# A change to a kernel

A Trainium2 kernel in Tile for eight cores. Each change is traced through the code before it is run; then its result is given, and at the end why.

## The inputs

From the reference program:

~~~python
D_MODEL = 2048
BATCH = 1
SEQ = 256
DEPTH = 1
ATT_HEADS = 8
ATT_QK_DIM = 128
ATT_V_DIM = 2 * ATT_QK_DIM
ATT_WIDTH = ATT_HEADS * ATT_V_DIM
ATT_Q_WIDTH = ATT_HEADS * 2 * ATT_QK_DIM
Q_BLOCK = 128
SSM_HEADS = 32
SSM_HEAD_DIM = 64
SSM_WIDTH = SSM_HEADS * SSM_HEAD_DIM
SSM_GROUPS = 4
SSM_STATE = 128
SSM_CONV = 4
SSM_CHUNK = 128
SSM_CONV_DIM = SSM_WIDTH + 2 * SSM_GROUPS * SSM_STATE
MIX_WIDTH = ATT_WIDTH + SSM_WIDTH
IN_WIDTH = 2 * ATT_Q_WIDTH + ATT_WIDTH + SSM_WIDTH + SSM_CONV_DIM + SSM_HEADS
D_FF = -(-8 * D_MODEL // (3 * 256)) * 256
RMS_EPS = 1e-6
SUB_EPS = 1e-5
kernel_name = "hymba_diffattn_ssd_hybrid_block"
_first_inputs = setup_float32
_narrow_inputs = setup_float32
~~~

The reference program's inputs, by name, type and shape, before any split over the cores:

~~~text
x: bfloat16 [1, 256, 2048]
norm_mix_w: bfloat16 [1, 2048]
w_in: bfloat16 [1, 2048, 11296]
lambda_q1: bfloat16 [1, 128]
lambda_k1: bfloat16 [1, 128]
lambda_q2: bfloat16 [1, 128]
lambda_k2: bfloat16 [1, 128]
subln_w: bfloat16 [1, 256]
conv_w: bfloat16 [1, 4, 3072]
conv_b: bfloat16 [1, 3072]
dt_bias: bfloat16 [1, 32]
a_log: bfloat16 [1, 32]
d_skip: bfloat16 [1, 32]
ssm_norm_w: bfloat16 [1, 2048]
w_out: bfloat16 [1, 4096, 2048]
norm_ffn_w: bfloat16 [1, 2048]
w_gate: bfloat16 [1, 2048, 5632]
w_up: bfloat16 [1, 2048, 5632]
w_down: bfloat16 [1, 5632, 2048]
norm_final_w: bfloat16 [2048]
~~~

## The kernel

This version passes the check below.

~~~python
from contextlib import ExitStack
import numpy as np
import ml_dtypes
import concourse.bass as bass
from concourse import mybir
F32 = mybir.dt.float32
BF16 = mybir.dt.bfloat16
ALU = mybir.AluOpType
AF = mybir.ActivationFunctionType
AX = mybir.AxisListType
ALL = ("core_a", "core_b", "hbm")
G8 = [list(range(8))]
def input_shard_spec():
    return {
        "w_out": (None, None, ALL),
        "w_gate": (None, None, ALL),
        "w_up": (None, None, ALL),
        "w_down": (None, None, ALL),
        "dt_bias": (None, ALL),
        "a_log": (None, ALL),
        "d_skip": (None, ALL),
        "ssm_norm_w": (None, ALL),
        "norm_ffn_w": (None, ALL),
        "norm_final_w": (ALL,),
    }
def _constants():
    p = np.arange(128)
    ident = np.eye(128, dtype=np.float32)
    tri = (p[:, None] <= p[None, :]).astype(np.float32)
    gt = (p[:, None] > p[None, :]).astype(np.float32)
    k = np.arange(256)
    d0 = k[None, :128] - p[:, None]
    d1 = k[None, :] - (128 + p[:, None])
    dist = np.concatenate([d0, d1], 1).astype(np.float32)
    dist[dist > 0] = -1.0e30
    return np.concatenate([ident, tri, gt, dist], 1).astype(ml_dtypes.bfloat16)
def kernel(tc, ins, outs):
    nc = tc.nc
    V, A, P, T, S = nc.vector, nc.scalar, nc.gpsimd, nc.tensor, nc.sync
    x = ins["x"]
    w_in = ins["w_in"]
    out = outs[0]
    cst_d = nc.inline_tensor(_constants(), name="cst")
    sl_d = nc.inline_tensor((2.0 ** -np.arange(1, 9)).astype(np.float32)[:, None], name="slopes")
    pid = nc.partition_id()
    grp = pid // 2
    with (
        tc.sbuf_pool(name="wt", bufs=1) as wp,
        tc.sbuf_pool(name="cst", bufs=1) as cp,
        tc.sbuf_pool(name="xch", bufs=1) as xp,
        tc.psum_pool(name="ps", bufs=1) as pp,
        ExitStack() as late_stack,
    ):
        early_stack = ExitStack()
        ap = early_stack.enter_context(tc.sbuf_pool(name="early", bufs=1))
        def after(a, b):
            tc.add_manual_dep(a.ins, b.ins.name, mybir.DependencyInfo(mybir.DependencyClass.NoSync, mybir.DependencyReason.DATA), reason="issue order")
            return a
        NLE, SILU = "natural_log_exp_and_others", "silu_and_others"
        def rl(nm):
            return ap.tile([128, 4, 128], BF16, tag="rl", bufs=8, name=nm)
        def f1(nm):
            return ap.tile([128, 256], F32, tag="f1", bufs=8, name=nm)
        def ps(shape, tag, bufs, dt=F32):
            return pp.tile(shape, dt, tag=tag, bufs=bufs, name=tag)
        def packed(pool, shape, nm, n=256):
            t = pool.tile(shape, mybir.dt.int32, name=nm)
            h = n // 2
            if len(shape) == 2:
                return t, t[:, 0:h].bitcast(BF16), t[:, h:shape[-1]].bitcast(F32)
            return t, t[:, :, 0:h].bitcast(BF16), t[:, :, h:shape[-1]].bitcast(F32)
        A.preload_act_table_set(NLE)
        prow1 = cp.tile([16, 128], BF16, name="prow1")
        A.dma_start(out=prow1[:], in_=ins["norm_mix_w"][0, :].rearrange("(k p) -> k p", p=128))
        cst = cp.tile([128, 768], BF16, name="cst")
        A.dma_start(out=cst[:, 0:128], in_=cst_d[:, 0:128])
        ident, tri, gtb, dist = cst[:, 0:128], cst[:, 128:256], cst[:, 256:384], cst[:, 384:768]
        xa = wp.tile([128, 2, 2048], BF16, tag="win", bufs=7, name="xa")
        w_q = wp.tile([128, 16, 256], BF16, tag="win", bufs=7, name="w_q")
        def load_x(e, cq):
            e.dma_start(out=xa[:, :, cq * 512:(cq + 1) * 512], in_=x[0, :, cq * 512:(cq + 1) * 512].rearrange("(t p) c -> p t c", p=128))
        def load_q(q):
            S.dma_start(out=w_q[:, 4 * q:4 * q + 4, :], in_=w_in[0, q * 512:(q + 1) * 512, bass.ds(pid * 256, 256)].rearrange("(k p) c -> p k c", p=128))
        load_x(S, 0)
        load_x(A, 1)
        load_q(0)
        load_x(S, 2)
        load_q(1)
        load_x(S, 3)
        load_q(2)
        load_q(3)
        prow2 = cp.tile([19, 128], BF16, name="prow2")
        conv_w, conv_b = ins["conv_w"], ins["conv_b"]
        slope = cp.tile([128, 1], F32, name="slope")
        P.dma_start(out=slope[:], in_=sl_d[bass.ds(pid, 1), :].to_broadcast([128, 1]))
        par = pid % 2
        bcoff = par * 512 + grp * 128
        coff = [2048 + bcoff, pid * 256, pid * 256 + 128]
        for j in range(3):
            P.dma_start(out=prow2[4 * j:4 * j + 4, :], in_=conv_w[0, :, bass.ds(coff[j], 128)])
        P.dma_start(out=prow2[12:13, :], in_=conv_b[:, bass.ds(coff[0], 128)])
        P.dma_start(out=prow2[13:15, :], in_=conv_b[0, bass.ds(coff[1], 256)].rearrange("(k p) -> k p", p=128))
        for i, nm in enumerate(["lambda_q1", "lambda_k1", "lambda_q2", "lambda_k2"]):
            P.dma_start(out=prow2[15 + i:16 + i, :], in_=ins[nm][:, :])
        wq_hist = []
        lim = [560000]
        def wdma(out, in_):
            ins_ = S.dma_start(out=out, in_=in_)
            n = 1
            for d in out.shape:
                n *= d
            tot, k = n, len(wq_hist)
            while k > 0 and (tot + wq_hist[k - 1][1] <= lim[0] or k > len(wq_hist) - 1):
                k -= 1
                tot += wq_hist[k][1]
            if k > 0:
                tc.add_manual_dep(ins_.ins, wq_hist[k - 1][0].ins.name,
                                  mybir.DependencyInfo(mybir.DependencyClass.Sync, mybir.DependencyReason.DATA), reason="pace weight loads")
            wq_hist.append((ins_, n))
            return ins_
        def wload(name, segs, parts=4):
            n = sum(c for _, c in segs)
            t = wp.tile([128, 16, n], BF16, tag="win", bufs=7, name=name)
            kk = 16 // parts
            for q in range(parts):
                o = 0
                for off, c in segs:
                    wdma(t[:, q * kk:(q + 1) * kk, o:o + c],
                         w_in[0, q * kk * 128:(q + 1) * kk * 128, bass.ds(off, c)].rearrange("(k p) c -> p k c", p=128))
                    o += c
            return t
        wdt = wp.tile([128, 16, 4], BF16, name="wdt")
        S.dma_start(out=wdt[:], in_=w_in[0, :, bass.ds(11264 + pid * 4, 4)].rearrange("(k p) c -> p k c", p=128))
        dtp = cp.tile([128, 12], BF16, name="dtp")
        for i, nm in enumerate(["dt_bias", "a_log", "d_skip"]):
            S.dma_start(out=dtp[:, 4 * i:4 * i + 4], in_=ins[nm][0, :].partition_broadcast(128))
        w_k = wload("w_k", [(2048 + pid * 256, 256)])
        S.dma_start(out=cst[:, 128:768], in_=cst_d[:, 128:768])
        w_bc = wload("w_bc", [(10240 + bcoff, 128)])
        w_v = wload("w_v", [(4096 + pid * 256, 256)])
        prow3 = cp.tile([6, 128], BF16, name="prow3")
        for i, nm in enumerate(["ssm_norm_w", "subln_w", "norm_ffn_w"]):
            S.dma_start(out=prow3[2 * i:2 * i + 2, :], in_=ins[nm][0, :].rearrange("(k p) -> k p", p=128))
        w_xs = wload("w_xs", [(8192 + pid * 256, 256)])
        w_z = wload("w_z", [(6144 + pid * 256, 256)])
        xres = cp.tile([128, 2, 256], BF16, name="xres")
        wdma(xres[:], x[0, :, bass.ds(pid * 256, 256)].rearrange("(t p) c -> p t c", p=128))
        wo = wp.tile([128, 32, 256], BF16, name="wo")
        for q in range(8):
            wdma(wo[:, 4 * q:4 * q + 4, :], ins["w_out"][0, q * 512:(q + 1) * 512, :].rearrange("(k p) c -> p k c", p=128))
        wga = [wp.tile([128, 4, 768], BF16, name=f"wga{q}") for q in range(4)]
        wgb = [wp.tile([128, 4, 640], BF16, name=f"wgb{q}") for q in range(4)]
        late_w = []
        def wlater(out, in_):
            late_w.append(lambda: wdma(out, in_))
        def wnext(n, gate=None):
            for i in range(n):
                d = late_w.pop(0)()
                if i == 0 and gate is not None:
                    tc.add_manual_dep(d.ins, gate.ins.name, mybir.DependencyInfo(mybir.DependencyClass.Sync, mybir.DependencyReason.DATA),
                                      reason="weights behind the exchange")
        for tl, c0, cn in ((wga, 0, 384), (wgb, 384, 320)):
            for q in range(4):
                for h in range(2):
                    for a, nm in enumerate(["w_gate", "w_up"]):
                        wlater(tl[q][:, 2 * h:2 * h + 2, a * cn:(a + 1) * cn],
                             ins[nm][0, q * 512 + h * 256:q * 512 + h * 256 + 256, c0:c0 + cn].rearrange("(k p) c -> p k c", p=128))
        mine_s0 = xp.tile([128, 256], BF16, name="mine_s0")
        every_s0 = xp.tile([128, 8, 256], BF16, name="every_s0")
        mine_s1 = [xp.tile([128, 128], BF16, name=f"mine_s1{t}") for t in range(2)]
        every_s1 = [xp.tile([128, 8, 128], BF16, name=f"every_s1{t}") for t in range(2)]
        mine_q = [xp.tile([128, 1], mybir.dt.int32, name=f"mine_q{t}") for t in range(2)]
        every_q = [xp.tile([128, 8, 1], mybir.dt.int32, name=f"every_q{t}") for t in range(2)]
        mine_a = [xp.tile([128, 256], BF16, name=f"mine_a{t}") for t in range(2)]
        every_a = [xp.tile([128, 8, 256], BF16, name=f"every_a{t}") for t in range(2)]
        sems = []
        def bcast(cc, dst, src):
            sem = sems.pop(0)
            if len(src.shape) == 3:
                src_ap, dst_ap = src[:].rearrange("p a f -> p (a f)"), dst[:].rearrange("p r a f -> p r (a f)")
            else:
                src_ap, dst_ap = src[:], dst[:, :, :]
            inc = cc.remote_dma_broadcast_einops(dst_ap, src_ap, remote_sem=sem, repeat="R p f -> S p R f")
            cc.wait_inc(sem, inc, acquire=[dst_ap])
        mine_bc = xp.tile([128, 256], BF16, name="mine_bc")
        every_bc = xp.tile([128, 8, 256], BF16, name="every_bc")
        cc_stack = ExitStack()
        cc = cc_stack.enter_context(tc.collective(replica_groups=G8, shared_outs=[t[:] for t in (every_bc, every_s0, *every_s1, *every_q, *every_a)], sems=8))
        sems.extend(cc.sems)
        onesf = cp.tile([128, 128], F32, name="onesf")
        V.memset(onesf[:], 1.0)
        onesb = cp.tile([128, 128], BF16, name="onesb")
        V.memset(onesb[:], 1.0)
        eps6 = cp.tile([128, 1], F32, name="eps6")
        V.memset(eps6[:], 1e-6)
        eps5 = cp.tile([128, 1], F32, name="eps5")
        V.memset(eps5[:], 1e-5)
        mhalf = cp.tile([128, 8], F32, name="mhalf")
        V.memset(mhalf[:], -0.5)
        upx = ap.tile([128, 3, 260], BF16, name="upx")
        V.memset(upx[:, :, 0:4], 0.0)
        identf = cp.tile([128, 128], F32, name="identf")
        wrm = ap.tile([128, 512], BF16, tag="rl", bufs=8, name="wrm")
        V.memset(wrm[:], 0.0)
        xT = ap.tile([128, 16, 256], BF16, name="xT")
        nmwf = cp.tile([128, 16], F32, name="nmwf")
        ssq = ap.tile([128, 2, 4], F32, name="ssq")
        ssx = ap.tile([128, 2], F32, name="ssx")
        def rsqrt_act(name, src, n, scale, eps):
            l = ap.tile([128, n], F32, name=name + "_l")
            r = ap.tile([128, n], F32, name=name)
            A.activation(out=l[:], in_=src, func=AF.Ln, scale=scale, bias=eps[:])
            return r, A.activation(out=r[:], in_=l[:], func=AF.Exp, scale=-0.5)
        def rsqrt_pow(name, src, n, scale, eps):
            l = ap.tile([128, n], F32, name=name + "_l")
            r = ap.tile([128, n], F32, name=name)
            V.tensor_scalar(out=l[:], in0=src, scalar1=scale, scalar2=eps, op0=ALU.mult, op1=ALU.add)
            P.tensor_tensor(out=r[:], in0=l[:], in1=mhalf[:, 0:n], op=ALU.pow)
            return r
        def bcast_rstd(name, rn, ts, r):
            pb = ps([128, 128 * len(ts)], "tp", 2)
            for i, t in enumerate(ts):
                dg = ap.tile([128, 128], F32, name=f"{name}_dg{t}")
                V.tensor_scalar(out=dg[:], in0=identf[:], scalar1=rn[:, i:i + 1], scalar2=None, op0=ALU.mult)
                T.matmul(out=pb[:, i * 128:(i + 1) * 128], lhsT=onesf[:], rhs=dg[:], start=True, stop=True)
            V.tensor_copy(out=r[:, ts[0] * 128:ts[0] * 128 + 128 * len(ts)], in_=pb[:])
        ev = []
        def at(t, f):
            ev.append((t, len(ev), f))
        def run():
            for _, _, f in sorted(ev, key=lambda e: e[:2]):
                f()
            ev.clear()
        def pj():
            return ps([128, 512], "proj", 3)[:, 0:256]
        def proj_at(t0, d, w, j, cell, nat=None, tok=None, tl=None):
            def piece(q):
                def f():
                    if q == 0:
                        cell.append(pj())
                    for k in range(4 * q, 4 * q + 4):
                        if tok is not None:
                            T.matmul(out=cell[0][:, 0:128], lhsT=w[:, k, j * 128:(j + 1) * 128], rhs=xT[:, k, tok * 128:(tok + 1) * 128], start=(k == 0), stop=(k == 15))
                        elif nat is None:
                            T.matmul(out=cell[0], lhsT=w[:, k, j * 128:(j + 1) * 128], rhs=xT[:, k, :], start=(k == 0), stop=(k == 15))
                        else:
                            T.matmul(out=cell[0], lhsT=xT[:, k, nat * 128:(nat + 1) * 128], rhs=w[:, k, :], start=(k == 0), stop=(k == 15))
                return f
            for q in range(4):
                at(tl[q] if tl else t0 + q * d, piece(q))
        SB = ap.tile
        def warm(n):
            def f():
                for q in range(n):
                    T.matmul(out=pw[:], lhsT=wrm[:, 0:128], rhs=wrm[:], start=True, stop=True)
            return f
        def f():
            V.tensor_copy(out=identf[:], in_=ident)
            pt = ps([128, 16], "tp", 2, BF16)
            T.transpose(out=pt[:], in_=prow1[:], identity=ident[0:16, 0:16])
            V.tensor_copy(out=nmwf[:], in_=pt[:])
        at(2.9, f)
        def x_sq(cq):
            def f():
                jk = ap.tile([128, 512], BF16, tag="jk_a", bufs=1, name="jk_a")
                A.activation(out=jk[:], in_=xa[:, 0, cq * 512:(cq + 1) * 512], func=AF.Square, accum_out=ssq[:, 0, cq:cq + 1])
                jk = ap.tile([128, 512], BF16, tag="jk_v", bufs=1, name="jk_v")
                xs_ = xa[:, 1, cq * 512:(cq + 1) * 512]
                V.scalar_tensor_tensor(out=jk[:], in0=xs_, scalar=1.0, in1=xs_, op0=ALU.mult, op1=ALU.mult, accum_out=ssq[:, 1, cq:cq + 1])
            return f
        def x_tr(kq):
            def f():
                pts = (ps([128, 2, 256], "mx", 3, BF16), ps([128, 2, 256], "tp", 2, BF16))
                for e in range(2):
                    for kk in range(2):
                        for t in range(2):
                            k = 4 * kq + 2 * e + kk
                            T.transpose(out=pts[e][:, kk, t * 128:(t + 1) * 128], in_=xa[:, t, k * 128:(k + 1) * 128], identity=ident)
                for kk in range(2):
                    k = 4 * kq + kk
                    V.tensor_scalar(out=xT[:, k, :], in0=pts[0][:, kk, :], scalar1=nmwf[:, k:k + 1], scalar2=None, op0=ALU.mult)
                for kk in range(2):
                    k = 4 * kq + 2 + kk
                    A.activation(out=xT[:, k, :], in_=pts[1][:, kk, :], func=AF.Copy, scale=nmwf[:, k:k + 1])
            return f
        def pair(p, w, q):
            def f():
                for j in range(2):
                    for k in range(4 * q, 4 * q + 4):
                        T.matmul(out=p[:, j, :], lhsT=w[:, k, j * 128:(j + 1) * 128], rhs=xT[:, k, :], start=(k == 0 and j == 0), stop=(k == 15 and j == 1))
            return f
        pq = ps([128, 2, 256], "proj", 3)
        pk = ps([128, 2, 256], "proj", 3)
        pw = ps([128, 512], "proj", 3)
        at(1.0, warm(5))
        for q, (ttr, tsq, tmm) in enumerate(((3.2, 2.8, 4.8), (4.0, 4.5, 6.2), (5.6, 6.15, 7.65), (7.2, 7.6, 8.6))):
            at(tsq, x_sq(q))
            at(ttr, x_tr(q))
            at(tmm, pair(pq, w_q, q))
        at(3.3, warm(1))
        at(9.0, lambda: V.tensor_reduce(out=ssx[:], in_=ssq[:], axis=AX.X, op=ALU.add))
        for q in range(4):
            at((10.75, 12.3, 13.4, 14.45)[q], pair(pk, w_k, q))
        qT = SB([128, 2, 256], BF16, name="qT")
        kT = SB([128, 2, 256], BF16, name="kT")
        vn = SB([128, 2, 256], BF16, name="vn")
        rxb = SB([128, 256], F32, name="rxb")
        rxq = SB([128, 2], F32, name="rxq")
        rx = SB([128, 2], F32, name="rx")
        rxl = SB([128, 2], F32, name="rxl")
        av = SB([128, 4], F32, name="av")
        pcol2 = cp.tile([128, 19], F32, name="pcol2")
        pcol3 = cp.tile([128, 6], F32, name="pcol3")
        cbh = SB([128, 1], F32, name="cbh")
        slw = SB([128, 2], F32, name="slw")
        dsk = SB([128, 2], F32, name="dsk")
        bias = SB([128, 384], F32, name="bias")
        diag = SB([128, 12, 128], BF16, name="diag")
        xacc = cp.tile([128, 2, 256], F32, name="xacc")
        def f():
            A.activation(out=qT[:], in_=pq[:], func=AF.Copy)
        at(11.15, f)
        def f():
            A.activation(out=rxl[:], in_=ssx[:], func=AF.Ln, scale=1.0 / 2048, bias=eps6[:])
            A.activation(out=rx[:], in_=rxl[:], func=AF.Exp, scale=-0.5)
            A.activation(out=av[:], in_=dtp[:, 4:8], func=AF.Exp)
        at(9.1, f)
        dgs = [SB([128, 128], F32, name=f"rxb_dg{t}") for t in range(2)]
        def f():
            for t in range(2):
                V.tensor_scalar(out=dgs[t][:], in0=identf[:], scalar1=rx[:, t:t + 1], scalar2=None, op0=ALU.mult)
        at(9.2, f)
        def f():
            pb = ps([128, 256], "tp", 2)
            for t in range(2):
                T.matmul(out=pb[:, t * 128:(t + 1) * 128], lhsT=onesf[:], rhs=dgs[t][:], start=True, stop=True)
            V.tensor_copy(out=rxb[:], in_=pb[:])
            V.tensor_scalar(out=rxq[:], in0=rx[:], scalar1=128 ** -0.5, scalar2=None, op0=ALU.mult)
        at(11.8, f)
        c_bc = []
        proj_at(15.5, 0.5, w_bc, 0, c_bc)
        def cols(dst, rows, n):
            pt = ps([128, n], "tp", 2, BF16)
            T.transpose(out=pt[:], in_=rows[:], identity=ident[0:n, 0:n])
            V.tensor_copy(out=dst[:], in_=pt[:])
        def f():
            cols(pcol2, prow2, 19)
            V.tensor_scalar(out=cbh[:], in0=pcol2[:, 12:13], scalar1=0.5, scalar2=None, op0=ALU.mult)
            for q in range(12):
                P.tensor_scalar(out=diag[:, q, :], in0=ident, scalar1=pcol2[:, q:q + 1], scalar2=None, op0=ALU.mult)
        at(13.35, f)
        at(12.0, lambda: P.tensor_scalar(out=bias[:], in0=dist, scalar1=slope[:], scalar2=None, op0=ALU.mult))
        def f():
            cols(pcol3, prow3, 6)
            V.tensor_scalar(out=slw[:], in0=pcol3[:, 2:4], scalar1=0.8, scalar2=None, op0=ALU.mult)
            dskv = dtp[:, 8:12].rearrange("p (j h) -> p j h", h=2)
            for hh in range(2):
                V.tensor_copy(out=dsk[64 * hh:64 * hh + 64, :], in_=dskv[64 * hh:64 * hh + 64, :, hh])
        at(24.85, f)
        t8 = {n: SB([128, 2, 4], F32, name=n) for n in ("dtr", "na", "ee", "ww", "lw", "cr", "l1", "dt", "adt", "lof", "hif")}
        adt_b = [SB([128, 2, 4], BF16, name=f"adt_b{i}") for i in range(2)]
        dt = t8["dt"]
        c_dt = []
        def f():
            c_dt.append(ps([128, 2, 4], "tp", 2))
            for t in range(2):
                for k in range(16):
                    T.matmul(out=c_dt[0][:, t, :], lhsT=xT[:, k, t * 128:(t + 1) * 128], rhs=wdt[:, k, :], start=(k == 0), stop=(k == 15))
        at(10.0, f)
        def f():
            for t in range(2):
                V.scalar_tensor_tensor(out=t8["dtr"][:, t, :], in0=c_dt[0][:, t, :], scalar=rx[:, t:t + 1], in1=dtp[:, 0:4], op0=ALU.mult, op1=ALU.add)
            V.scalar_tensor_tensor(out=t8["na"][:], in0=t8["dtr"][:], scalar=-1.0, in1=t8["dtr"][:], op0=ALU.mult, op1=ALU.min)
            A.activation(out=t8["ee"][:], in_=t8["na"][:], func=AF.Exp)
        at(10.8, f)
        def f():
            V.tensor_scalar(out=t8["ww"][:], in0=t8["ee"][:], scalar1=1.0, scalar2=None, op0=ALU.add)
            V.scalar_tensor_tensor(out=t8["cr"][:], in0=t8["ww"][:], scalar=-1.0, in1=t8["ee"][:], op0=ALU.add, op1=ALU.subtract)
            A.activation(out=t8["lw"][:], in_=t8["ww"][:], func=AF.Ln)
            A.preload_act_table_set("exp_and_others")
        at(10.95, f)
        def f():
            V.tensor_tensor(out=t8["l1"][:], in0=t8["lw"][:], in1=t8["cr"][:], op=ALU.subtract)
            V.scalar_tensor_tensor(out=dt[:], in0=t8["dtr"][:], scalar=0.0, in1=t8["l1"][:], op0=ALU.max, op1=ALU.add)
        at(11.0, f)
        def f():
            V.scalar_tensor_tensor(out=t8["adt"][:], in0=dt[:], scalar=-1.0, in1=av[:].unsqueeze(1).to_broadcast([128, 2, 4]), op0=ALU.mult, op1=ALU.mult)
        at(11.1, f)
        def f():
            V.tensor_copy(out=adt_b[0][:], in_=t8["adt"][:])
        at(11.2, f)
        def f():
            V.tensor_tensor(out=t8["lof"][:], in0=t8["adt"][:], in1=adt_b[0][:], op=ALU.subtract)
            V.tensor_copy(out=t8["hif"][:], in_=adt_b[0][:])
            V.tensor_copy(out=adt_b[1][:], in_=t8["lof"][:])
        at(11.3, f)
        R = [[rl(f"R{c}_{i}") for i in range(2)] for c in range(2)]
        def mk_R(c, i):
            def f():
                for h in range(4):
                    r_ = t8[("hif", "lof")[i]][:, c, h:h + 1]
                    if c == 0:
                        V.tensor_scalar(out=R[c][i][:, h, :], in0=tri, scalar1=r_, scalar2=None, op0=ALU.mult)
                    else:
                        A.activation(out=R[c][i][:, h, :], in_=tri, func=AF.Copy, scale=r_)
            return f
        at(12.0, mk_R(0, 0))
        at(12.1, mk_R(0, 1))
        at(12.2, mk_R(1, 0))
        at(12.3, mk_R(1, 1))
        cacc, cth = f1("cacc"), f1("cth")
        at(18.1, lambda: V.tensor_tensor(out=upx[:, 2, 4:260], in0=c_bc[0], in1=rxb[:], op=ALU.mult))
        def f():
            pc = ps([128, 256], "mx", 3)
            for tap in range(4):
                T.matmul(out=pc[:], lhsT=diag[:, tap, :], rhs=upx[:, 2, 1 + tap:257 + tap], start=(tap == 0), stop=(tap == 3))
            A.activation(out=cth[:], in_=pc[:], func=AF.Tanh, scale=0.5, bias=cbh[:])
            V.tensor_scalar(out=cacc[:], in0=pc[:], scalar1=0.5, scalar2=cbh[:], op0=ALU.mult, op1=ALU.add)
            V.scalar_tensor_tensor(out=mine_bc[:], in0=cth[:], scalar=1.0, in1=cacc[:], op0=ALU.add, op1=ALU.mult)
            bcast(cc, every_bc, mine_bc)
        at(19.15, f)
        at(15.5, lambda: V.tensor_tensor(out=kT[:], in0=pk[:], in1=rxb[:].unsqueeze(1).to_broadcast([128, 2, 256]), op=ALU.mult))
        lpr = SB([128, 2], F32, name="lpr")
        lex = SB([128, 2], F32, name="lex")
        nlam = SB([128, 1], F32, name="nlam")
        def f():
            lamv = pcol2[:, 15:19].rearrange("p (a b) -> p a b", b=2)
            V.tensor_tensor(out=lpr[:], in0=lamv[:, :, 0], in1=lamv[:, :, 1], op=ALU.mult)
        at(15.0, f)
        def f():
            plm = ps([128, 2], "tp", 2)
            T.matmul(out=plm[:], lhsT=onesf[:], rhs=lpr[:], start=True, stop=True)
            A.activation(out=lex[:], in_=plm[:], func=AF.Exp)
            V.scalar_tensor_tensor(out=nlam[:], in0=lex[:, 1:2], scalar=-0.2, in1=lex[:, 0:1], op0=ALU.add, op1=ALU.subtract)
        at(16.93, f)
        c_v = ([], [])
        for t in range(2):
            proj_at(0, 0, w_v, 0, c_v[t], nat=t, tl=[y + 0.01 * t for y in (18.1, 20.6, 22.7, 23.8)])
            at(24.86 + 0.01 * t, lambda t=t: A.activation(out=vn[:, t, :], in_=c_v[t][0], func=AF.Copy, scale=rx[:, t:t + 1]))
        c_s = [[], []]
        def f():
            for t in range(2):
                n = 128 * (t + 1)
                psc = ps([128, 2, n], "mx", 3)
                c_s[t].append(psc)
                for c in range(2):
                    T.matmul(out=psc[:, c, :], lhsT=qT[:, c, t * 128:(t + 1) * 128], rhs=kT[:, c, 0:n], start=True, stop=True)
        at(16.55, f)
        sm_t = {}
        def smax(t):
            n = 128 * (t + 1)
            d = sm_t
            for nm, sh, ty in (("sc", [128, 2, n], F32), ("nm", [128, 2], F32), ("sm", [128, 2], F32), ("e", [128, 2, n], F32),
                               ("rc", [128, 2], F32), ("nl", [128, 1], F32), ("t1", [128, n], F32), ("pr", [128, n], BF16)):
                d[nm, t] = SB(sh, ty, name=f"{nm}{t}")
            def a():
                V.scalar_tensor_tensor(out=d["sc", t][:], in0=c_s[t][0][:], scalar=rxq[:, t:t + 1],
                                       in1=bias[:, 128 * t:128 * t + n].unsqueeze(1).to_broadcast([128, 2, n]), op0=ALU.mult, op1=ALU.add)
            def m():
                V.tensor_reduce(out=d["nm", t][:], in_=d["sc", t][:], axis=AX.X, op=ALU.max, negate=True)
            def x():
                for c in range(2):
                    A.activation(out=d["e", t][:, c, :], in_=d["sc", t][:, c, :], func=AF.Exp, bias=d["nm", t][:, c:c + 1], accum_out=d["sm", t][:, c:c + 1])
            def b():
                V.reciprocal(out=d["rc", t][:], in_=d["sm", t][:])
                V.tensor_tensor(out=d["nl", t][:], in0=d["rc", t][:, 1:2], in1=nlam[:], op=ALU.mult)
                V.tensor_scalar(out=d["t1", t][:], in0=d["e", t][:, 1, :], scalar1=d["nl", t][:], scalar2=None, op0=ALU.mult)
                V.scalar_tensor_tensor(out=d["pr", t][:], in0=d["e", t][:, 0, :], scalar=d["rc", t][:, 0:1], in1=d["t1", t][:], op0=ALU.mult, op1=ALU.add)
            return a, m, x, b
        for t, tts in ((0, (16.6, 16.7, 17.0, 20.9)), (1, (18.15, 18.2, 19.9, 21.9))):
            for f, tt in zip(smax(t), tts):
                at(tt, f)
        cbt = SB([128, 384], BF16, name="cbt")
        def f():
            pcb = ps([128, 384], "mx", 3)
            bT = every_bc[:, bass.ds(grp * 2, 1), :].rearrange("p o f -> p (o f)")
            cT = every_bc[:, bass.ds(grp * 2 + 1, 1), :].rearrange("p o f -> p (o f)")
            T.matmul(out=pcb[:, 0:256], lhsT=bT[:, 0:128], rhs=cT, start=True, stop=True)
            T.matmul(out=pcb[:, 256:384], lhsT=bT[:, 128:256], rhs=cT[:, 128:256], start=True, stop=True)
            V.tensor_tensor(out=cbt[:].rearrange("p (a b) -> p a b", b=128)[:, 0::2, :],
                            in0=pcb[:].rearrange("p (a b) -> p a b", b=128)[:, 0::2, :],
                            in1=tri.unsqueeze(1).to_broadcast([128, 2, 128]), op=ALU.mult)
            A.activation(out=cbt[:, 128:256], in_=pcb[:, 128:256], func=AF.Copy)
        at(24.9, f)
        Ls, Ms = {}, {}
        def decay(i, c):
            def f():
                pl = ps([128, 4, 128], "mx", 3)
                for q in range(2):
                    T.matmul(out=pl[:], lhsT=gtb if i < 2 else onesb[:], rhs=R[c][q][:], start=(q == 0), stop=(q == 1 and i < 2))
                if i == 2:
                    for q in range(2):
                        T.matmul(out=pl[:], lhsT=gtb, rhs=adt_b[q][:, 0, :].unsqueeze(2).to_broadcast([128, 4, 128]), start=False, stop=(q == 1))
                Ls[i] = rl(f"L{i}")
                A.activation(out=Ls[i][:], in_=pl[:], func=AF.Exp)
            return f
        def mk_M(i, o):
            def f():
                Ms[i] = rl(f"M{i}")
                V.tensor_tensor(out=Ms[i][:], in0=Ls[i][:], in1=cbt[:, o:o + 128].unsqueeze(1).to_broadcast([128, 4, 128]), op=ALU.mult)
            return f
        for i, c, o, tl, tm in ((0, 0, 0, 19.65, 25.0), (1, 1, 256, 20.1, 26.15), (2, 1, 128, 21.7, 26.2)):
            at(tl, decay(i, c))
            at(tm, mk_M(i, o))
        on = SB([128, 2, 256], BF16, name="on")
        osq = SB([128, 2, 256], BF16, name="osq")
        att = {}
        def att_t(t):
            oss, orl, ro = (SB([128, 1], F32, name=f"{n}{t}") for n in ("oss", "orl", "ro"))
            pT = SB([128, 128 * (t + 1)], BF16, name=f"pT{t}")
            def tr():
                pTp = ps([128, 128 * (t + 1)], "tp", 2, BF16)
                for kb in range(t + 1):
                    T.transpose(out=pTp[:, kb * 128:(kb + 1) * 128], in_=sm_t["pr", t][:, kb * 128:(kb + 1) * 128], identity=ident)
                V.tensor_copy(out=pT[:], in_=pTp[:])
            def pv():
                po = ps([128, 256], "mx", 3)
                att[t] = po
                for kb in range(t + 1):
                    T.matmul(out=po[:], lhsT=pT[:, kb * 128:(kb + 1) * 128], rhs=vn[:, kb, :], start=(kb == 0), stop=(kb == t))
                A.activation(out=osq[:, t, :], in_=po[:], func=AF.Square, accum_out=oss[:])
                V.tensor_scalar(out=orl[:], in0=oss[:], scalar1=1.0 / 256, scalar2=1e-5, op0=ALU.mult, op1=ALU.add)
                P.tensor_tensor(out=ro[:], in0=orl[:], in1=mhalf[:, 0:1], op=ALU.pow)
            def nrm():
                V.tensor_scalar(out=on[:, t, :], in0=att[t][:], scalar1=ro[:], scalar2=None, op0=ALU.mult)
            def snd():
                pot = ps([128, 2, 128], "tp", 2, BF16)
                for j in range(2):
                    T.transpose(out=pot[:, j, :], in_=on[:, t, j * 128:(j + 1) * 128], identity=ident)
                V.tensor_tensor(out=mine_a[t][:].rearrange("p (j f) -> p j f", j=2), in0=pot[:], in1=slw[:].unsqueeze(2).to_broadcast([128, 2, 128]), op=ALU.mult)
                bcast(cc, every_a[t], mine_a[t])
            return tr, pv, nrm, snd
        for t, times in ((0, (23.7, 26.1, 27.0, 28.0)), (1, (24.84, 26.75, 27.9, 29.55))):
            for f, tt in zip(att_t(t), times):
                at(tt, f)
        at(22.2, lambda: A.preload_act_table_set(SILU))
        xsT = SB([128, 2, 256], BF16, name="xsT")
        Xn = SB([128, 2, 2, 128], BF16, name="Xn")
        zs = [f1(f"zs{j}") for j in range(2)]
        ysum = [f1(f"ysum{j}") for j in range(2)]
        ysq = SB([128, 2, 256], BF16, name="ysq")
        c_x, c_z, c_y = ([], []), ([], []), {}
        def xs_evict(j):
            return lambda: V.tensor_tensor(out=upx[:, j, 4:260], in0=c_x[j][0], in1=rxb[:], op=ALU.mult)
        def conv(j):
            def f():
                pc = ps([128, 256], "mx", 3)
                for tap in range(4):
                    T.matmul(out=pc[:], lhsT=diag[:, 4 + 4 * j + tap, :], rhs=upx[:, j, 1 + tap:257 + tap], start=(tap == 0), stop=(tap == 3))
                A.activation(out=xsT[:, j, :], in_=pc[:], func=AF.Silu, bias=pcol2[:, 13 + j:14 + j])
            return f
        def xtr(j):
            def f():
                pxt = ps([128, 2, 128], "tp", 2, BF16)
                for c in range(2):
                    T.transpose(out=pxt[:, c, :], in_=xsT[:, j, c * 128:(c + 1) * 128], identity=ident)
                V.tensor_tensor(out=Xn[:, j, :, :].rearrange("p c (h d) -> p c h d", h=2), in0=pxt[:].rearrange("p c (h d) -> p c h d", h=2),
                                in1=dt[:, :, 2 * j:2 * j + 2].unsqueeze(3).to_broadcast([128, 2, 2, 64]), op=ALU.mult)
            return f
        def ssm_y(j):
            def f():
                py = ps([128, 256], "mx", 3)
                for hh in range(2):
                    h = 2 * j + hh
                    o = py[64 * hh:64 * hh + 64, :]
                    xh = [Xn[:, j, c, 64 * hh:64 * hh + 64] for c in range(2)]
                    T.matmul(out=o[:, 0:128], lhsT=xh[0], rhs=Ms[0][:, h, :], start=True, stop=True)
                    T.matmul(out=o[:, 128:256], lhsT=xh[1], rhs=Ms[1][:, h, :], start=True, stop=False)
                    T.matmul(out=o[:, 128:256], lhsT=xh[0], rhs=Ms[2][:, h, :], start=False, stop=True)
                V.scalar_tensor_tensor(out=ysum[j][:], in0=xsT[:, j, :], scalar=dsk[:, j:j + 1], in1=py[:], op0=ALU.mult, op1=ALU.add)
            return f
        def z_evict(j, sl=slice(0, 256)):
            def f():
                zr = f1("zr")
                V.tensor_tensor(out=zr[:, sl], in0=c_z[j][0] if j == 0 else c_z1[sl.start // 128][0][:, 0:128], in1=rxb[:, sl], op=ALU.mult)
                A.activation(out=zs[j][:, sl], in_=zr[:, sl], func=AF.Silu)
            return f
        def gate(j, sl=slice(0, 256)):
            def f():
                mine, every = (mine_s0, every_s0) if j == 0 else (mine_s1[sl.start // 128], every_s1[sl.start // 128])
                gi = V.scalar_tensor_tensor(out=mine[:], in0=ysum[j][:, sl], scalar=pcol3[:, j:j + 1], in1=zs[j][:, sl], op0=ALU.mult, op1=ALU.mult)
                bcast(cc, every, mine)
                if j == 0:
                    lim[0] = 450000
                if sl.start == 0:
                    wnext(2 - j, gi)
            return f
        def ygate(j, sl=slice(0, 256), eng=P):
            def f():
                yg = f1("yg")
                eng.tensor_tensor(out=yg[:, sl], in0=ysum[j][:, sl], in1=zs[j][:, sl], op=ALU.mult)
                A.activation(out=ysq[:, j, sl], in_=yg[:, sl], func=AF.Square)
            return f
        c_z1 = ([], [])
        H = [slice(0, 128), slice(128, 256)]
        proj_at(0, 0, w_xs, 0, c_x[0], tl=(25.1, 25.65, 26.2, 26.9))
        at(27.5, xs_evict(0))
        proj_at(0, 0, w_z, 0, c_z[0], tl=(27.5, 28.02, 30.8, 31.9))
        at(28.5, conv(0))
        proj_at(0, 0, w_xs, 1, c_x[1], tl=(29.0, 29.6, 30.1, 30.7))
        at(30.6, xtr(0))
        at(31.35, xs_evict(1))
        at(31.4, ssm_y(0))
        at(32.4, conv(1))
        at(32.45, z_evict(0))
        proj_at(0, 0, w_z, 1, c_z1[0], tl=(32.95, 33.2, 33.6, 33.9), tok=0)
        at(33.4, gate(0))
        at(33.5, xtr(1))
        at(33.55, ygate(0))
        proj_at(0, 0, w_z, 1, c_z1[1], tl=(34.2, 34.75, 34.8, 35.0), tok=1)
        at(34.4, ssm_y(1))
        at(34.45, z_evict(1, H[0]))
        at(34.5, gate(1, H[0]))
        at(34.6, ygate(1, H[0], V))
        at(35.5, z_evict(1, H[1]))
        at(35.7, gate(1, H[1]))
        at(35.8, ygate(1, H[1]))
        pa, pg = [], []
        def att_out(t, r0, r1):
            def f():
                if r0 == 0:
                    pa.append(ps([128, 512], "mx", 3))
                for r in range(r0, r1):
                    for j in range(2):
                        T.matmul(out=pa[t][:, 0:256], lhsT=every_a[t][:, r, j * 128:(j + 1) * 128],
                                 rhs=wo[:, 2 * r + j, :], start=(r == 0 and j == 0), stop=(r == 7 and j == 1))
                if r1 == 8:
                    V.tensor_tensor(out=xacc[:, t, :], in0=pa[t][:, 0:256], in1=xres[:, t, :], op=ALU.add)
            return f
        def ssm_out0(t, r0, r1):
            def f():
                for g in range(2 if r0 == 0 else 0):
                    pg.append(ps([128, 2, 256], "proj", 3) if len(pg) < 3 else ps([128, 2, 256], "mx", 3))
                for r in range(r0, r1):
                    T.matmul(out=pg[2 * t + r // 4][:, r // 2 % 2, :], lhsT=every_s0[:, r, t * 128:(t + 1) * 128], rhs=wo[:, 16 + 2 * r, :],
                             start=(r % 4 == 0), stop=False)
            return f
        def ss_send(t):
            def f():
                pss = ps([128, 1], "tp", 2)
                for j in range(2):
                    T.matmul(out=pss[:], lhsT=ysq[:, j, t * 128:(t + 1) * 128], rhs=onesb[:, 0:1], start=(j == 0), stop=(j == 1))
                qi = V.tensor_copy(out=mine_q[t][:].bitcast(F32), in_=pss[:])
                bcast(cc, every_q[t], mine_q[t])
                if t == 0:
                    wnext(7, qi)
            return f
        ssg = [cp.tile([128, 4], F32, name=f"ssg{t}") for t in range(2)]
        rgl = [cp.tile([128, 4], F32, name=f"rgl{t}") for t in range(2)]
        rgs = [cp.tile([128, 4], F32, name=f"rg{t}") for t in range(2)]
        def rstd_g(t):
            ssv = every_q[t][:].bitcast(F32).rearrange("p (g a) o -> p g (a o)", a=2)
            V.tensor_tensor(out=ssg[t][:], in0=ssv[:, :, 0], in1=ssv[:, :, 1], op=ALU.add)
            A.activation(out=rgl[t][:], in_=ssg[t][:], func=AF.Ln, scale=1.0 / 512, bias=eps5[:])
            A.activation(out=rgs[t][:], in_=rgl[t][:], func=AF.Exp, scale=-0.5)
        at(35.65, lambda: A.preload_act_table_set(NLE))
        at(35.9, att_out(0, 0, 5))
        at(37.4, ss_send(0))
        at(37.5, att_out(0, 5, 8))
        at(38.1, ss_send(1))
        at(38.0, ssm_out0(0, 0, 4))
        at(38.2, ssm_out0(0, 4, 8))
        ORDERED = {mybir.EngineType.SP, mybir.EngineType.Pool, mybir.EngineType.PE, mybir.EngineType.DVE, mybir.EngineType.Activation}
        with tc.manual_schedule(engines=ORDERED):
            run()
        cc_stack.close()
        early_stack.close()
        ap = late_stack.enter_context(tc.sbuf_pool(name="late", bufs=1, reuse_waits="tile"))
        xch_x = [(packed(ap, [128, 129], f"mine_x{t}"), packed(ap, [128, 8, 129], f"every_x{t}")) for t in range(2)]
        NO = (256, 128, 128)
        I32 = mybir.dt.int32
        mine_o = [packed(ap, [128, n // 2 + 1], f"mine_o{i}", n) for i, n in enumerate(NO)]
        eo0 = ap.tile([128, 1, 8, 129], I32, name="eo0")
        eo1 = ap.tile([128, 2, 8, 65], I32, name="eo1")
        every_o = (eo0[:, 0, :, :], eo1[:, 0, :, :], eo1[:, 1, :, :])
        mine_g = [ap.tile([128 if j < 5 else 64, 256], BF16, name=f"mine_g{j}") for j in range(6)]
        every_gp = [wp.tile([128, 2, 8, 256], BF16, tag="win", bufs=7, name=f"every_gp{q}") for q in range(3)]
        every_g = [every_gp[j // 2][0:128 if j < 5 else 64, j % 2, :, :] for j in range(6)]
        eg5 = every_gp[2][:, 1, :, :]
        shared = [e[0] for _, e in xch_x] + list(every_o) + every_g
        cc = late_stack.enter_context(tc.collective(replica_groups=G8, shared_outs=[t if i in (2, 3, 4) else t[:, :, :] for i, t in enumerate(shared)], sems=11))
        sems.extend(cc.sems)
        wdp = [wp.tile([128, 2, 8, 256], BF16, tag="win", bufs=7, name=f"wd{q}") for q in range(3)]
        wd = [wdp[j // 2][:, j % 2, :, :] for j in range(5)]
        wdh = wdp[2][:, 1, :, :]
        wdr = ins["w_down"][0, :, :].rearrange("(r f) c -> r f c", r=8)
        for j in (0, 1, 2, 5, 3, 4):
            if j < 5:
                for e in range(2):
                    wlater(wd[j][:, 4 * e:4 * e + 4, :], wdr[4 * e:4 * e + 4, j * 128:(j + 1) * 128, :].rearrange("r p c -> p r c"))
            else:
                for e in range(2):
                    wlater(wdh[64 * e:64 * e + 64, 0:4, :], wdr[e::2, 640:704, :].rearrange("r p c -> p r c"))
        nfin = cp.tile([128, 256], BF16, name="nfin")
        wlater(nfin[:], ins["norm_final_w"][:].partition_broadcast(128))
        x1 = ap.tile([128, 2, 256], F32, name="x1")
        x1b = ap.tile([128, 2, 256], BF16, name="x1b")
        x1sq = ap.tile([128, 2, 256], BF16, name="x1sq")
        rfb = ap.tile([128, 256], F32, name="rfb")
        px = []
        def ssm_out1(t):
            for r in range(8):
                T.matmul(out=pg[2 * t + r // 4][:, r // 2 % 2, :], lhsT=every_s1[t][:, r, :], rhs=wo[:, 17 + 2 * r, :],
                         start=False, stop=(r % 4 == 3))
        def x1_g(t):
            for g in range(4):
                o = xacc[:, t, :] if g < 3 else x1b[:, t, :]
                V.scalar_tensor_tensor(out=o, in0=pg[2 * t + g // 2][:, g % 2, :], scalar=rgs[t][:, g:g + 1], in1=xacc[:, t, :],
                                       op0=ALU.mult, op1=ALU.add)
        def x1_t(t):
            px.append(ps([128, 2, 128], "tp", 2, BF16))
            for j in range(2):
                T.transpose(out=px[t][:, j, :], in_=x1b[:, t, j * 128:(j + 1) * 128], identity=ident)
        def x1_s(t):
            m_i, m_b, m_f = xch_x[t][0]
            A.activation(out=x1sq[:, t, :], in_=x1b[:, t, :], func=AF.Square, accum_out=m_f)
            xi = V.tensor_tensor(out=m_b.rearrange("p (j f) -> p j f", j=2), in0=px[t][:], in1=pcol3[:, 4:6].unsqueeze(2).to_broadcast([128, 2, 128]), op=ALU.mult)
            bcast(cc, xch_x[t][1][0], m_i)
            wnext(6 if t == 0 else len(late_w), xi)
            V.scalar_tensor_tensor(out=x1[:, t, :], in0=pg[2 * t + 1][:, 1, :], scalar=rgs[t][:, 3:4], in1=xacc[:, t, :], op0=ALU.mult, op1=ALU.add)
        with tc.manual_schedule(engines=ORDERED):
            rstd_g(0)
            ssm_out1(0)
            x1_g(0)
            att_out(1, 0, 8)()
            x1_t(0)
            x1_s(0)
            rstd_g(1)
            ssm_out0(1, 0, 8)()
            ssm_out1(1)
            x1_g(1)
            A.preload_act_table_set(SILU)
        def hk(k, t):
            return xch_x[t][1][1][:, k // 2, (k % 2) * 128:(k % 2) * 128 + 128]
        def glu(parts):
            pend = []
            for j, pg_, pu_, ts in parts:
                np_ = 128 if j < 5 else 64
                n = 128 * len(ts)
                sl = slice(ts[0] * 128, ts[0] * 128 + n)
                lo = 0 if j < 5 else 64
                g = ap.tile([np_, n], F32, tag=f"ff_g{n}", bufs=3, name="ff_g")
                V.tensor_tensor(out=g[:], in0=pg_, in1=rfb[0:np_, sl], op=ALU.mult)
                th = ap.tile([np_, n], F32, tag=f"ff_t{n}", bufs=3, name="ff_t")
                A.activation(out=th[:], in_=g[:], func=AF.Silu)
                u = ap.tile([np_, n], F32, tag=f"ff_u{n}", bufs=3, name="ff_u")
                V.tensor_tensor(out=u[:], in0=pu_, in1=rfb[lo:lo + np_, sl], op=ALU.mult)
                pend.append((j, sl, th, u))
                if len(pend) > 1:
                    fin(*pend.pop(0))
            fin(*pend.pop(0))
        def fin(j, sl, th, u):
            V.tensor_tensor(out=mine_g[j][:, sl], in0=th[:], in1=u[:], op=ALU.mult)
            if sl.stop == 256:
                bcast(cc, every_g[j], mine_g[j])
        pA = []
        def ffn_a(t, q0, q1):
            for q in range(q0, q1):
                for j in range(3):
                    for a in range(2):
                        for k in range(4 * q, 4 * q + 4):
                            T.matmul(out=pA[j][:, a, t * 128:(t + 1) * 128], lhsT=wga[q][:, k % 4, a * 384 + j * 128:a * 384 + (j + 1) * 128],
                                     rhs=hk(k, t), start=(k == 0 and a == 0), stop=(k == 15 and a == 1))
        def ffn_r(t):
            e_f = xch_x[t][1][2]
            ssf = ap.tile([128, 1], F32, name=f"ssf{t}")
            V.tensor_reduce(out=ssf[:], in_=e_f.rearrange("p r t -> p t r"), axis=AX.X, op=ALU.add)
            return rsqrt_pow(f"rf{t}", ssf[:], 1, 1.0 / 2048, 1e-6)
        def ffn_g(t):
            glu([(j, pA[j][:, 0, t * 128:(t + 1) * 128], pA[j][:, 1, t * 128:(t + 1) * 128], [t]) for j in range(3)])
        wm = ap.tile([128, 16, 128], BF16, name="wm")
        def wm_copy(q):
            P.tensor_copy(out=wm[:, 4 * q:4 * q + 4, :].rearrange("p k (a c) -> p k a c", a=2),
                          in_=wgb[q][:].rearrange("p k (a c) -> p k a c", a=2)[:, :, :, 256:320])
        pD = [ps([128, n], "mx", 3) for n in NO]
        order = [0, 1, 2, 5, 3, 4]
        def down(j, i):
            t, c0 = (0, 0) if i == 0 else (1, 128 * (i - 1))
            for r in range(8 if j < 5 else 4):
                w = wd[j][:, r, c0:c0 + NO[i]] if j < 5 else wdh[:, r, c0:c0 + NO[i]]
                g = every_g[j][:, r, t * 128:(t + 1) * 128] if j < 5 else eg5[:, 2 * r, t * 128:(t + 1) * 128]
                T.matmul(out=pD[i][:], lhsT=g, rhs=w, start=(j == 0 and r == 0), stop=(j == 4 and r == 7))
        def gate_up_b(j):
            p = ps([128, 2, 256], "tp" if j == 5 else "proj", 2 if j == 5 else 3)
            if j == 5:
                for t in range(2):
                    for k in range(16):
                        T.matmul(out=p[:, 0, t * 128:(t + 1) * 128], lhsT=wm[:, k, :], rhs=hk(k, t), start=(k == 0), stop=(k == 15))
                glu([(j, p[0:64, 0, :], p[64:128, 0, :], [0, 1])])
            else:
                o = (j - 3) * 128
                for a in range(2):
                    for t in range(2):
                        for k in range(16):
                            T.matmul(out=p[:, a, t * 128:(t + 1) * 128], lhsT=wgb[k // 4][:, k % 4, a * 320 + o:a * 320 + o + 128],
                                     rhs=hk(k, t), start=(k == 0), stop=(k == 15))
                glu([(j, p[:, 0, :], p[:, 1, :], [0, 1])])
        x2 = ap.tile([128, 2, 256], F32, name="x2")
        x2sq = ap.tile([128, 2, 256], BF16, name="x2sq")
        def x2_send(i):
            t, c0 = (0, 0) if i == 0 else (1, 128 * (i - 1))
            cs = slice(c0, c0 + NO[i])
            m_i, m_b, m_f = mine_o[i]
            V.tensor_tensor(out=x2[:, t, cs], in0=pD[i][:], in1=x1[:, t, cs], op=ALU.add)
            A.activation(out=x2sq[:, t, cs], in_=x2[:, t, cs], func=AF.Square, accum_out=m_f)
            V.tensor_tensor(out=m_b, in0=x2[:, t, cs], in1=nfin[:, cs], op=ALU.mult)
            bcast(cc, every_o[i], m_i)
        rOs = {}
        def fin_r(t):
            e = (eo0, eo1)[t]
            h, n = (1, 128) if t == 0 else (2, 64)
            sso = ap.tile([128, 1], F32, name=f"sso{t}")
            V.tensor_reduce(out=sso[:], in_=e[:, :, :, n:n + 1].bitcast(F32).rearrange("p h r o -> p o (h r)"), axis=AX.X, op=ALU.add)
            rOs[t], _ = rsqrt_act(f"rO{t}", sso[:], 1, 1.0 / 2048, eps6)
        def fin_o(t, e, r0, r1):
            h, n = (1, 128) if t == 0 else (2, 64)
            src = (eo0, eo1)[t][:, :, r0:r1, 0:n].bitcast(BF16)
            ob = ap.tile([128, r1 - r0, 256], BF16, name=f"ob{t}{r0}")
            o = ob[:].rearrange("p r (h c) -> p h r c", h=h)
            if e is V:
                V.tensor_scalar(out=o, in0=src, scalar1=rOs[t][:], scalar2=None, op0=ALU.mult)
            else:
                A.activation(out=o, in_=src, func=AF.Copy, scale=rOs[t][:])
            S.dma_start(out=out[0, t * 128:(t + 1) * 128, r0 * 256:r1 * 256].rearrange("p (r c) -> p r c", c=256), in_=ob[:])
        with tc.manual_schedule(engines=ORDERED):
            for j in range(3):
                pA.append(ps([128, 2, 256], "proj", 3))
            ffn_a(0, 0, 1)
            x1_t(1)
            x1_s(1)
            rf0 = ffn_r(0)
            ffn_a(0, 1, 3)
            bcast_rstd("rfb", rf0, [0], rfb)
            ffn_a(0, 3, 4)
            ffn_g(0)
            rf1 = ffn_r(1)
            ffn_a(1, 0, 3)
            bcast_rstd("rfb", rf1, [1], rfb)
            ffn_a(1, 3, 4)
            for q in range(3):
                wm_copy(q)
            ffn_g(1)
            wm_copy(3)
            gate_up_b(3)
            gate_up_b(5)
            for j in (0, 1):
                for i in range(3):
                    down(j, i)
            V.tensor_copy(out=eg5[64:128, 0::2, :], in_=eg5[0:64, 1::2, :])
            gate_up_b(4)
            A.preload_act_table_set(NLE)
            for j in (2, 5, 3):
                down(j, 0)
            for i in (1, 2):
                down(2, i)
            down(4, 0)
            x2_send(0)
            for i in (1, 2):
                for j in (5, 3, 4):
                    down(j, i)
                x2_send(i)
            fin_r(0)
            for r0 in range(0, 8, 2):
                fin_o(0, V, r0, r0 + 2)
            fin_r(1)
            fin_o(1, V, 0, 2)
            fin_o(1, A, 2, 4)
            fin_o(1, V, 4, 6)
            fin_o(1, V, 6, 8)
~~~

## The check

Each version is built for the chip and then run in the instruction-level simulator with its race detector on. The run must end, and the outputs must be finite and agree with the reference within bounds. A version can fail by a data race, a semaphore race, a deadlock, NaN or inf, wrong values, a read of memory that it has not written, or a refusal by the build. The simulator fills memory that was never written with NaN and refuses most reads of bytes that still belong to an earlier tile. Tile gives a tile its slot at its first write; tiles of one tag take their slots in the order in which the code first writes them, while other ready work may be reordered; a deadlock over slots is found when the kernel is built.

## Change 1, to the kernel above

~~~diff
--- before.py
+++ after.py
@@ -583,7 +583,7 @@
                 if j == 0:
                     lim[0] = 450000
                 if sl.start == 0:
-                    wnext(2 - j, gi)
+                    wnext(2 - 2 * j, gi)
             return f
         def ygate(j, sl=slice(0, 256), eng=P):
             def f():
@@ -643,7 +643,7 @@
                 qi = V.tensor_copy(out=mine_q[t][:].bitcast(F32), in_=pss[:])
                 bcast(cc, every_q[t], mine_q[t])
                 if t == 0:
-                    wnext(7, qi)
+                    wnext(8, qi)
             return f
         ssg = [cp.tile([128, 4], F32, name=f"ssg{t}") for t in range(2)]
         rgl = [cp.tile([128, 4], F32, name=f"rgl{t}") for t in range(2)]
@@ -697,16 +697,21 @@
         x1b = ap.tile([128, 2, 256], BF16, name="x1b")
         x1sq = ap.tile([128, 2, 256], BF16, name="x1sq")
         rfb = ap.tile([128, 256], F32, name="rfb")
+        asum = [ap.tile([128, 256], F32, name=f"asum{t}") for t in range(2)]
+        a01 = [[ap.tile([128, 256], F32, name=f"a{g}{t}") for g in range(2)] for t in range(2)]
         px = []
         def ssm_out1(t):
             for r in range(8):
                 T.matmul(out=pg[2 * t + r // 4][:, r // 2 % 2, :], lhsT=every_s1[t][:, r, :], rhs=wo[:, 17 + 2 * r, :],
                          start=False, stop=(r % 4 == 3))
         def x1_g(t):
-            for g in range(4):
-                o = xacc[:, t, :] if g < 3 else x1b[:, t, :]
-                V.scalar_tensor_tensor(out=o, in0=pg[2 * t + g // 2][:, g % 2, :], scalar=rgs[t][:, g:g + 1], in1=xacc[:, t, :],
+            for g in range(2):
+                A.activation(out=a01[t][g][:], in_=pg[2 * t][:, g, :], func=AF.Copy, scale=rgs[t][:, g:g + 1])
+            P.tensor_tensor(out=asum[t][:], in0=a01[t][0][:], in1=a01[t][1][:], op=ALU.add)
+            for g in (2, 3):
+                V.scalar_tensor_tensor(out=xacc[:, t, :], in0=pg[2 * t + 1][:, g - 2, :], scalar=rgs[t][:, g:g + 1], in1=xacc[:, t, :],
                                        op0=ALU.mult, op1=ALU.add)
+            V.tensor_tensor(out=x1b[:, t, :], in0=xacc[:, t, :], in1=asum[t][:], op=ALU.add)
         def x1_t(t):
             px.append(ps([128, 2, 128], "tp", 2, BF16))
             for j in range(2):
@@ -717,7 +722,7 @@
             xi = V.tensor_tensor(out=m_b.rearrange("p (j f) -> p j f", j=2), in0=px[t][:], in1=pcol3[:, 4:6].unsqueeze(2).to_broadcast([128, 2, 128]), op=ALU.mult)
             bcast(cc, xch_x[t][1][0], m_i)
             wnext(6 if t == 0 else len(late_w), xi)
-            V.scalar_tensor_tensor(out=x1[:, t, :], in0=pg[2 * t + 1][:, 1, :], scalar=rgs[t][:, 3:4], in1=xacc[:, t, :], op0=ALU.mult, op1=ALU.add)
+            V.tensor_tensor(out=x1[:, t, :], in0=xacc[:, t, :], in1=asum[t][:], op=ALU.add)
         with tc.manual_schedule(engines=ORDERED):
             rstd_g(0)
             ssm_out1(0)
~~~

### Trace

1. The diff, hunk by hunk.
 - `gate`: `wnext(2 - j, gi)` becomes `wnext(2 - 2 * j, gi)`. This alters how many queued weight loads leave `late_w`, and their gate.
 - `ss_send`: `wnext(7, qi)` becomes `wnext(8, qi)`, on the same list.
 - New SBUF tiles in `ap` (by then the "late" pool): `asum0`, `asum1`, `a00`, `a10`, `a01`, `a11`, each [128, 256] F32.
 - `x1_g`: groups 0 and 1 leave `pg[2t]` through ScalarE copies, GpSimd adds them, VectorE folds groups 2 and 3 into `xacc`, and a final add writes `x1b`.
 - `x1_s`: `x1` becomes `xacc + asum`, with no read of PSUM.

2. Weight list. The two loops over `wga` and `wgb` queue 2·4·2·2 = 32 entries. `gate(0)` pops 2. `gate(1, H[0])` now asks for 0, so `range(0)` runs no body and no pop or gate is made. `gate(1, H[1])` has `sl.start` 128 and skips the call. `ss_send(0)` pops 8. The total is 10, as 2 + 1 + 7 was, so `x1_s(0)` still takes entries 10 to 15 and `x1_s(1)` takes the rest by `len(late_w)`. The FIFO order and the destinations are unchanged. One load moves behind `qi`, an earlier VectorE copy that depends on no late weight. No cycle arises there.

3. Values. For t = 0, `att_out(0, 5, 8)` writes `xacc[:, 0, :] = pa + xres`. The copies give a00 = rg0·G0 and a10 = rg1·G1, and `asum0` holds their sum. The loop `for g in (2, 3)` reads `pg[1][:, 0, :]` and `pg[1][:, 1, :]`, the same places as `g // 2` and `g % 2` gave. Then `x1b` is base + G2 + G3 + G0 + G1. For `x1`, is group 3 lost, since the old line added it there? No: `xacc` now holds it already, and `xacc + asum` has all four terms once. For t = 1 the base comes from `att_out(1, 0, 8)`, traced before `x1_g(1)`. The values agree except for rounding.

4. Operand rules. `A.activation(... func=AF.Copy, scale=rgs[t][:, g:g + 1])` reads fp32 PSUM with a [128,1] pointer scale, which ScalarE may do. `P.tensor_tensor` has only SBUF operands, so GpSimd's lack of a PSUM port is not touched. The VectorE lines have at most one PSUM input, and all operands start at partition 0. Copy is among the cheap functions that the Trainium skill puts in every table set, so the NLE set stays usable until `preload_act_table_set(SILU)`, which is traced after `x1_g(1)`.

5. Ordering and banks. ScalarE reads `pg[2t]` while VectorE reads `pg[2t + 1]`. For t = 0 these are two "proj" tiles; for t = 1 one "proj" and one "mx" tile. Each is 2·256·4 = 2048 bytes, a whole bank, so the two engines do not meet in one bank. The GpSimd add reads two ScalarE outputs, and VectorE reads `asum`; both are ordinary tile dependencies that get semaphores. Each new name is written once, before its first read in the code order.

6. Slots and queues. Could an earlier or later release of `pg` close a cycle? `pA` takes three "proj" slots at `ffn_a(0, 0, 1)`, after `x1_g(1)` in the code. The last reads of `pg[0]` and `pg[2]` are now ScalarE copies in `x1_g`, and that of `pg[1]` is VectorE's g = 3 line; all precede `ffn_a`. Those copies wait on `rgs`, which wait on `every_q`, sent in the first schedule. On the GpSimd queue, `asum1` follows the send of `mine_x0` and precedes that of `mine_x1`. The former does not depend on `asum1`, and every core issues in the same order. No cycle is found.

7. Space. The six tiles add 6 · 1024 = 6144 bytes per partition. Is there room? The limit is 224 KiB less 16 KiB of descriptor scratch, which is how the Trainium skill's SBUF page arrives at about 208 KiB: 212992 bytes. Each tile is padded to 32 bytes per partition.
 - "wt": 7·8192 + 128 (`wdt`) + 16384 (`wo`) + 4·6144 (`wga`) + 4·5120 (`wgb`) = 118912.
 - "cst": `prow1`–`prow3` 768, `cst` 1536, `slope` and `dtp` 64, `xres` 1024, `onesf` 512, `onesb` 256, `eps6`, `eps5` and `mhalf` 96, `identf` 512, `nmwf` 64, `pcol2` 96, `pcol3` 32, `xacc` 2048, six `ssg`/`rgl`/`rg` 192, `nfin` 512 = 7712.
 - "xch": `mine_s0` 512, `every_s0` 4096, `mine_s1` 512, `every_s1` 4096, both `q` pairs 128, `mine_a` 1024, `every_a` 8192, `mine_bc` 512, `every_bc` 4096 = 23168.
 The three come to 149792, which leaves 63200 for "late".

8. "late", in bytes: `mine_x` 2·544 = 1088; `every_x` 2·4128 = 8256; `mine_o` 544 + 2·288 = 1120; `eo0` 4128; `eo1` 4160; `mine_g` 6·512 = 3072; `x1` 2048; `x1b`, `x1sq`, `rfb` 3072. Subtotal 26944. The `ff_g/t/u128` tags take 9·512 = 4608 and the 256 ones 9·1024 = 9216. `ssf` and `rf` with its `_l` take 6·32 = 192. `rfb_dg` takes 1024, `wm` 4096, `x2` 2048, `x2sq` 1024, `sso` and `rO` 192. The eight `ob{t}{r0}` names take 8·1024 = 8192. Subtotal 57536, which fitted in 63200 with 5664 spare. With 6144 more the total is 63680, which is 480 bytes past the room.

9. Does anything take those 480 bytes back? The early pool is closed before "late" opens and is already left out; by a rough sum it needs about 54 KB, so it does not set the peak. `ap` is rebound before `rsqrt_act` and `bcast_rstd` run for the FFN, so their tiles are rightly counted in "late". Distinct names with `bufs=1` and no `tag=` make distinct slots, as the list-built `wga` requires. Without the 32-byte padding, about 750 bytes would come off and the total would just fit. The verdict therefore hangs on the padding and on the exact scratch size; any constants that the builder itself places would only add to the total.

10. Weighing. The dataflow, engine rules, PSUM banks and weight order all close. The one fault found is the SBUF total, 149792 + 63680 = 213472 against 212992. If it holds, the build meets it before any run. The margin is small, so some doubt remains. The forecast is a refusal by the build for lack of SBUF space.

Verdict before the run: the build refuses it (chance of passing: 33 in 100).

### Result

The version was refused by the build.

~~~text
ValueError: Not enough space for pool "late" with 62.1875 kb per partition, max_allocated=0 in MemoryType.SB. There was 61.5625 kb per partition left
Pool allocated at kernel.py:788
~~~

## Trying a fix

Steps 7 to 9 found this. The message's 62.1875 kb is step 9's 63680 bytes for "late"; its 61.5625 kb left is 63040 bytes, 160 below step 7's 63200. The shortage is 640 bytes, and the six new tiles `asum` and `a01` set it off.

~~~diff
--- before.py
+++ after.py
@@ -699,5 +699,5 @@
         rfb = ap.tile([128, 256], F32, name="rfb")
         asum = [ap.tile([128, 256], F32, name=f"asum{t}") for t in range(2)]
-        a01 = [[ap.tile([128, 256], F32, name=f"a{g}{t}") for g in range(2)] for t in range(2)]
+        a01 = [[ap.tile([128, 256], F32, name=f"a{g}") for g in range(2)]] * 2
         px = []
         def ssm_out1(t):
~~~

Both halves now share one pair of `a01` tiles, so "late" needs 2048 bytes less: 61632 against 63040, with 1408 spare. The ScalarE copies for t = 1 must wait for the GpSimd add of t = 0, which precedes them in code and depends on nothing later. `asum0` and `asum1` stay separate for `x1`. The remaining risk is a fault that the space refusal hid. Chance of passing: 88 in 100.

The patched version passed the check.

The run confirms that the patched version builds and passes the check; it was not run on a chip. The 63680 bytes that the try ascribes to step 9 are the total of step 8. The patch cures the fault by needing less space, with the sums kept as the change wrote them. It gives up separate `a01` buffers for the two halves, so the t = 1 copies wait for the t = 0 GpSimd add. Writing that add's result into `a01[t][0]` in place of `asum` would free as much; no run tried it.

## Why change 1 failed

The rule comes from the message: a pool must fit as a whole in what the pools still open leave, and "wt", "cst" and "xch" are open beside "late". Each separately named tile there without a `tag=` has its own slot for the pool's whole life. Before the change, 5504 spare bytes kept these lines within the room; six tiles of 1024 bytes exceed that.

On a chip. The build refuses this version, so no program exists and nothing reaches a chip.

The trace in hindsight. The forecast was right. Steps 7 and 8 decided it. Step 7's "leaves 63200" is false, as the try shows; the printed tiles do add to 149792, and neither the code nor the message says what takes the 160 bytes. From it follow step 8's "5664 spare" (5504) and "480 bytes past the room" (640), and step 9's "those 480 bytes". Step 10's comparison inherits the same gap. The exact match of the pool's size settles step 9's doubt over the 32-byte padding. Step 9 also misnames a helper: `ffn_r` calls `rsqrt_pow`, and `rsqrt_act` runs only in `fin_r`, after the FFN; the tiles of both count in "late", so the sum stands.

To carry over. When a change adds separately named tiles to a pool of a nearly full SBUF, add up that pool with padding and every pool still open beside it, and compare the spare bytes with the growth.
